# A change to a kernel

A Trainium2 kernel in raw Bass. Each change is traced through the code before it is run; then its result is given, and at the end why.

## The inputs

From the reference program:

~~~python
D_MODEL = 1024
BATCH = 1
SEQ = 256
DEPTH = 1
MEM_LEN = 256
HEAD_DIM = 64
N_HEADS = D_MODEL // HEAD_DIM
N_KV_GROUPS = 4
HEADS_PER_GROUP = N_HEADS // N_KV_GROUPS
CMP_BLOCK = 32
CMP_STRIDE = 16
SEL_BLOCK = 64
SEL_TOP_N = 16
WINDOW = 512
Q_BLOCK = 128
SEL_Q_CHUNK = 16
CONV_CH = D_MODEL
CONV_WIDTH = 31
X_HEADS = 4
X_HEAD_DIM = D_MODEL // X_HEADS
D_FF = int(math.ceil(8 * D_MODEL / 3 / 256)) * 256
REL_BUCKETS = 32
REL_MAX_DIST = 128
EPS = 1e-6
SPLIT_SIZES = (
    2 * CONV_CH,
    N_HEADS * HEAD_DIM,
    N_KV_GROUPS * HEAD_DIM,
    N_KV_GROUPS * HEAD_DIM,
    N_KV_GROUPS * HEAD_DIM,
    N_KV_GROUPS * HEAD_DIM,
    N_KV_GROUPS * HEAD_DIM,
    N_KV_GROUPS * HEAD_DIM,
    3 * N_HEADS,
    D_MODEL,
    D_MODEL,
)
N_IN = sum(SPLIT_SIZES)
SPLIT_POINTS = tuple(int(v) for v in np.cumsum(SPLIT_SIZES)[:-1])
D_MIX = D_MODEL
D_A = D_MIX // 2
D_B = D_MIX - D_A
A_GROUPS = 8
A_GROUP_DIM = D_A // A_GROUPS
CHUNK = 128
B_HEADS = 8
N_KEYS = 128
def setup_inputs(seed=0):
    out = dict(first_inputs(seed))
    for name, value in second_inputs(seed + 1).items():
        if name != "x":
            out[name + "_2"] = value
    return out
def setup_inputs(seed=0):
    import zlib
    import numpy as np
    out = dict(_drawn_inputs(seed))
    spreads = {}
    factors = {'norm_mix_g': 3.104,
     'conv_ln_g': 2.726,
     'norm_x_g': 6.649,
     'ln_v_g_2': 10.55,
     'ln_v_b_2': 9.861,
     'b_spatial_2': 10.412,
     'out_norm_a_g_2': 10.774,
     'out_norm_b_g_2': 10.305,
     'norm2_g_2': 9.936,
     'final_norm_g_2': 8.178,
     'conv_dw_b': 3.234,
     'conv_ln_b': 4.726,
     'norm_ffn_g': 4.305}
    for name, (base, spread) in spreads.items():
        noise = np.random.default_rng([zlib.crc32(name.encode()), seed]).standard_normal(out[name].shape)
        drawn = base * np.exp(spread * noise) if base else spread * noise
        out[name] = __import__('jax').numpy.asarray(drawn.astype(out[name].dtype))
    for name, factor in factors.items():
        out[name] = (out[name] * factor).astype(out[name].dtype)
    return out
~~~

## The kernel

This version passes the check below. Parts that the changes do not touch are left out, as marked.

~~~python
from contextlib import ExitStack
import math
import numpy as np
import concourse.bass as bass
from concourse import mybir
F32 = mybir.dt.float32
F32R = mybir.dt.float32r
BF16 = mybir.dt.bfloat16
U32 = mybir.dt.uint32
ALU = mybir.AluOpType
ACT = mybir.ActivationFunctionType
AX = mybir.AxisListType.X
P = 128
S = 256
TT = S // P
D = 1024
KC = D // P
RING = 4
EPS = 1e-6
FAR = 1e30
MIN_CEILING = 1e29
G, R, HD = 4, 4, 64
NH = G * R
# ... lines 24 to 28 left out
H2, HD2 = 8, 64
# ... lines 30 to 44 left out
(G_MIX, G_X, G_FFN, G_FINAL, G_NORM1, G_NORM2, CONV_B, CONV_LNG, CONV_LNB, G_OUT2, G_BOTH) = range(11)
def build(nc, stream, xT_d, memT_d, cols_d, dw_d, onehot_d, relb_d, pos_d, w1_d, w2_d, ident_d, iota_d,
          lnv_d, rope_d, wsT_d, bs_d, lc_d, skT_d, fg_d, out_d):
    ctx = ExitStack()
    with ctx:
        def sb(name, shape, dt=F32):
            return ctx.enter_context(nc.sbuf_tensor(name, shape, dt))
        def sem(name):
            return ctx.enter_context(nc.semaphore(name))
# ... lines 54 to 57 left out
        a_hi, a_lo = a_parts[:, :, 0, :], a_parts[:, :, 1, :]
# ... lines 59 to 61 left out
        ident = sb("ident", [P, P])
        ones = sb("ones_mean", [P, P])
        std = sb("std", [P, S])
# ... lines 65 to 67 left out
        eps = sb("eps", [P, 1])
        spare = sb("spare", [P, 1])
        mx = sb("row_max", [P, 2, 6])
        sums = sb("row_sum", [P, 2, 6])
        rinv = sb("row_scale", [P, 2, 6])
        def at(offset, *dims):
            n = int(np.prod(dims))
            v = arena[:, offset:offset + n]
            if len(dims) == 2:
                v = v.rearrange("p (a b) -> p a b", a=dims[0])
            elif len(dims) == 3:
                v = v.rearrange("p (a b c) -> p a b c", a=dims[0], b=dims[1])
            elif len(dims) == 4:
                v = v.rearrange("p (a b c d) -> p a b c d", a=dims[0], b=dims[1], c=dims[2])
            return v
        xT = at(0, KC, S)
        hf = at(2048, KC, S)
        sq = at(4096, KC, S)
# ... lines 86 to 91 left out
        bias = at(17408, NH, 384)
# ... lines 93 to 108 left out
        cols = at(32568, 11, KC)
# ... lines 110 to 118 left out
        ua, va = at(6144, TT, 512), at(7168, TT, 512)
        q2, k2, v2 = (at(8192 + 1024 * n, TT, 512) for n in range(3))
        wsT = at(11264, 8, P)
        lnv = at(12288, 2, 512)
        rope = at(13312, TT, 2, 32)
        bs = at(13440, 8)
        stat = at(13448, 32)
        qk2T = at(13824, 2, 4, S)
        lc = at(15872, TT, S)
# ... lines 128 to 134 stand in the diff
        eq = at(16384, 2048).bitcast(BF16).rearrange("p (k j n) -> p k j n", k=2, j=TOPK)
        prod = at(18432, 2048).bitcast(BF16).rearrange("p (k j n) -> p k j n", k=2, j=TOPK)
        steps = at(29072, 1024).bitcast(BF16).rearrange("p (j n) -> p j n", j=TOPK)
        sc = at(20480, TT, 2 * PH, NK)
# ... lines 139 to 155 left out
        std_hot = std[:].rearrange("p (b i) -> p b i", i=NEXP)
        row_hot = [[act_hot[:, j, :] for j in range(TB)], [std_hot[:, 0, :], std_hot[:, 1, :], ident[:], ones[:]]]
# ... lines 158 to 160 left out
        bank = [ctx.enter_context(nc.psum_tensor(f"bank{b}", [P, 512], F32)) for b in range(8)]
# ... lines 162 to 167 left out
        bank_free = [sem(f"bank_free{b}") for b in range(8)]
# ... lines 169 to 182 left out
        opnd_hi = sem("opnd_hi")
# ... lines 184 to 222 left out
        stat_ready = sem("stat_ready")
        stat_std = sem("stat_std")
        ln2 = sem("ln2")
        mixed = sem("mixed")
        roped = sem("roped")
# ... lines 228 to 236 stand in the diff
        ffn_bank = sem("ffn_bank")
        sk_s = sem("sk_s")
        routed = sem("routed")
        route_t = sem("route_t")
# ... lines 241 to 257 left out
        U = FIRST
        (O_MEM, O_MIX, O_XV, O_CONV, O_Y, O_X, O_XO, O_FFN, O_2, O_MIX2, O_PEER, O_EXP) = range(12)
# ... lines 260 to 266 left out
        uses, filled, base = [0] * 8, {}, {}
        def pwout_unit(kind, n):
            return U["pwout"] + PWOUT.index((kind, n))
        def emptied(eng, name):
            b, n = filled[name]
            eng.wait_ge(bank_free[b], n)
        block = ctx.enter_context(nc.Block())
        @block.sync
        def _(sp):
# ... lines 276 to 299 left out
        def _(pe):
            def take(b, name=None):
                if uses[b]:
                    pe.wait_ge(bank_free[b], uses[b])
                uses[b] += 1
                if name is not None:
                    filled[name] = (b, uses[b])
# ... lines 307 to 476 left out
            def nsa_values(pair):
                take(6, ("o", pair))
                o = bank[6]
                both = (2 * pair, 2 * pair + 1)
# ... lines 481 to 483 left out
                for b in range(2):
                    for kt in range(2):
                        for hh in both:
# ... lines 487 to 489 left out
                            pe.matmul(o[r, kt * P:S], vrows[:, kt, v0], pT[:, hh % 2, b, n], start=b == 0 and kt == 0, stop=False,
                                      skip_group_check=True)
                for hh in both:
                    c, r, g, gp = head(hh)
                    pe.matmul(o[r, 0:S], vcmp[0:NCMP, gp, r], pT[0:NCMP, hh % 2, :, 384:512], start=False, stop=True,
                              skip_group_check=True).then_inc(attended, 1)
# ... lines 496 to 680 left out
            for t in range(TT):
                take(4 + t, ("va", t))
            for j in range(3):
                row_unit(U["va"], j, 4, O_2)
            norm_rows(6)
            row_unit(U["va"], 3, 4, O_2)
# ... lines 687 to 689 left out
            def rotated_transposes(n):
                pe.wait_ge(roped, n + 1)
                for half in range(2):
                    take(6 + half, ("qk", n, half))
                    for j in range(2):
                        c = 2 * half + j
                        for t in range(TT):
                            src = (q2, k2)[n][:, t, c * P:(c + 1) * P]
                            m = pe.transpose(bank[6 + half][:, j * S + t * P:j * S + (t + 1) * P], src, ident[:])
                    m.then_inc(qk_t, 1)
            for t in range(TT):
                take(4 + t, ("ua", t))
            row_unit(U["ua"], 0, 4)
            rotated_transposes(0)
            for j in range(1, 4):
                row_unit(U["ua"], j, 4)
# ... lines 706 to 715 stand in the diff
                for h in (2 * pair, 2 * pair + 1):
                    take(4 + h % 2, ("s2", h))
                for t in range(TT):
                    for h in (2 * pair, 2 * pair + 1):
                        r = slice((h % 2) * HD2, (h % 2 + 1) * HD2)
                        m = pe.matmul(bank[4 + h % 2][:, t * S:(t + 1) * S], qk2T[r, 0, pair, t * P:(t + 1) * P], qk2T[r, 1, pair, :],
                                      start=True, stop=True)
                        if t == TT - 1:
                            m.then_inc(s2, 1)
# ... lines 725 to 763 stand in the diff
            scores2(0)
            for t in range(TT):
# ... lines 766 to 783 stand in the diff
                emptied(pe, ("wq2", hp))
                take(b, ("sk", hp))
                for t in range(TT):
                    m = pe.matmul(bank[b][:, t * NK:(t + 1) * NK], qq[:, hp, t * P:(t + 1) * P], skT[:, hp % 2, :],
# ... lines 788 to 792 left out
            for n in range(2 * PH):
# ... lines 794 to 797 left out
                if n == 9:
                    pe.wait_ge(norm_out, 2 * KC)
                    take(7, ("cols", N_PEER))
                    for t in range(TT):
                        m = pe.transpose(bank[7][:, t * P:(t + 1) * P], std[:, t * P:(t + 1) * P], ident[:])
# ... lines 803 to 902 left out
        def _(pool):
            pool.wait_ge(landed[1], 16)
            pool.dma_start(xT, xT_d).then_inc(x_in, 16)
            pool.dma_start(onehot[0:32], onehot_d).then_inc(onehot_in, 16)
            pool.dma_start(relb[0:32], relb_d).then_inc(onehot_in, 16)
            pool.dma_start(cols[:, 0:10, :], cols_d).then_inc(consts_in, 16)
            pool.dma_start(ident[:], ident_d).then_inc(consts_in, 16)
            pool.dma_start(dw, dw_d).then_inc(consts_in, 16)
            pool.memset(ones[:], 1.0 / D).then_inc(init, 1)
            pool.memset(eps[:], EPS).then_inc(init, 1)
# ... lines 913 to 919 left out
            def bias_rows(pair):
                rows = bass.AP(bias_d, 2 * pair * 512 + 1, [[1, P], [512, 2], [1, 384]])
                pool.dma_start(bias[:, 2 * pair:2 * pair + 2, :], rows).then_inc(bias_in[pair % 2], 16)
# ... lines 923 to 941 left out
            for hh in range(NH):
# ... lines 943 to 959 left out
                for pair, after_head in enumerate((1, 3, 9)):
                    if hh == after_head:
                        pool.wait_ge(taps, 2 * (CONV_W - 1) * (pair + 1))
                        if pair == 0:
                            pool.tensor_tensor(csum, cacc[:, 0, :], cacc[:, 1, :], ALU.add).then_inc(csum_seq, 1)
                        else:
                            pool.wait_ge(csum_seq, 2 * pair - 1)
                            pool.tensor_tensor(csum, csum, cacc[:, 2 * pair, :], ALU.add).then_inc(csum_seq, 1)
                            pool.wait_ge(csum_seq, 2 * pair)
                            pool.tensor_tensor(csum, csum, cacc[:, 2 * pair + 1, :], ALU.add).then_inc(csum_seq, 1)
            for h in range(XH):
                pool.wait_ge(xs_rinv, h + 1)
                emptied(pool, ("xs", h))
                for t in range(TT):
                    v = xprob[:, h % 2, t * S:(t + 1) * S]
                    ins = pool.tensor_scalar(v, v, rinv[:, h % 2, t:t + 1], 1.0, ALU.mult, ALU.mult)
                ins.then_inc(xs_scaled, 1)
            pool.wait_ge(norm_sum, 3)
            for dst, src in ((wsT, wsT_d), (rope, rope_d), (bs, bs_d), (lc, lc_d), (skT, skT_d), (iota, iota_d)):
                pool.dma_start(dst, src).then_inc(const2_in, 16)
# ... lines 980 to 985 stand in the diff
                emptied(pool, ("route", t))
            for n in range(BLOCKS):
                q = n % 2
                if n >= 2:
                    pool.wait_ge(wall_ps, n - 1)
                for j in range(TB):
                    token = slice(n * TB + j, n * TB + j + 1)
# ... lines 993 to 995 left out
            pool.dma_start(fg, fg_d.to_broadcast([P, D])).then_inc(fg_in, 16)
        @block.scalar
        def _(act):
            rounded, seq = [0], [0]
            def hi(u, slot):
# ... lines 1001 to 1004 left out
                act.activation(dst, raw[:, slot, :], ACT.Copy).then_inc(hi_ready, 1)
            def hi_to(n):
                for u in range(rounded[0], min(n, UNITS)):
                    hi(u, u % RING)
                rounded[0] = max(rounded[0], n)
            def after(ins):
                ins.then_inc(act_seq, 1)
                seq[0] += 1
                act.wait_ge(act_seq, seq[0])
# ... lines 1014 to 1016 left out
            def copy_cols(name, n, dst, scale=1.0, func=ACT.Copy):
                from_unit(U[name] + n)
                b, _ = filled[(name, n)]
                act.activation(dst, bank[b][:, 0:S], func, scale=scale).then_inc(bank_free[b], 1)
            def copy_rows(name, first, dst, scale=1.0, func=ACT.Copy):
                from_unit(first + 3)
                for t in range(TT):
                    b, _ = filled[(name, t)]
                    act.activation(dst[t], bank[b][:, :], func, scale=scale).then_inc(bank_free[b], 1)
            def norm(k, b=3):
                act.wait_ge(norm_sum, k + 1)
                act.activation(std[:], bank[b][:, 0:S], ACT.Sqrt, bias=eps[:, 0:1]).then_inc(bank_free[b], 1)
            def sqrt_ahead():
                act.activation(spare[:], eps[:], ACT.Sqrt)
            def squares(c):
                act.activation(sq[:, c, :], xT[:, c, :], ACT.Square).then_inc(norm_sq, 1)
# ... lines 1033 to 1037 left out
            def operand(k, source, ready):
                hi_to(FIRST_USE[k] + RING - 2)
                for c in range(KC):
# ... lines 1041 to 1045 left out
                    act.activation(a_hi[:, c, :], source(c), ACT.Copy).then_inc(opnd_hi, 1)
# ... lines 1047 to 1049 left out
            def row_std(v, n):
                act.wait_ge(stat_ready, n)
                act.activation(v, v, ACT.Sqrt, bias=eps[:, 0:1]).then_inc(stat_std, 1)
            for half in range(2):
                act.wait_ge(mem_in[half], 16)
                for c in range(half * KC // 2, (half + 1) * KC // 2):
                    act.activation(a_hi[:, c, :], hf[:, c, :], ACT.Copy).then_inc(opnd_hi, 1)
                if half == 0:
                    act.wait_ge(landed[0], 16)
                    act.activation(w_hi[:, 0, 0:D // 2], raw[:, 0, 0:D // 2], ACT.Copy).then_inc(first_half_hi, 1)
                    act.activation(w_hi[:, 0, D // 2:D], raw[:, 0, D // 2:D], ACT.Copy).then_inc(hi_ready, 1)
# ... lines 1061 to 1063 left out
            for j in range(8):
# ... lines 1065 to 1067 left out
                if j == 1:
                    act.wait_ge(x_in, 16)
                    act.activation(sq, xT, ACT.Square).then_inc(norm_sq, 1)
                if j == 2:
                    act.wait_ge(brow_done, 1)
                    act.activation(brow[0:NH, S:2 * S], bank[2][0:NH, 0:S], ACT.Copy, scale=-1.0).then_inc(bank_free[2], 1)
# ... lines 1074 to 1081 left out
            for j in range(KC):
# ... lines 1083 to 1085 left out
                b, _ = filled[("uconv", 2 * j + 1)]
# ... lines 1087 to 1129 left out
            b, _ = filled[("gates", "rows")]
# ... lines 1131 to 1134 left out
            b, _ = filled[("gates", "turned")]
# ... lines 1136 to 1152 left out
            def nsa_out(pair):
                act.wait_ge(attended, 2 * pair + 2)
                b, _ = filled[("o", pair)]
# ... lines 1156 to 1183 left out
            act.activation(std[:], bank[1][:, 0:S], ACT.Sqrt, bias=eps[:, 0:1]).then_inc(bank_free[1], 1)
            hi_to(U["xv"] + 3 + RING)
            for c in range(KC):
                act.wait_ge(conv_ln, c + 1)
                act.activation(sq[:, c, :], hf[:, c, :], ACT.Silu, bias=cols[:, CONV_LNB, c:c + 1]).then_inc(conv_act, 1)
            copy_rows("xv0", U["xv"], [vx[:, t, 0:512] for t in range(TT)])
            for j in range(4):
# ... lines 1191 to 1193 left out
                for c in (2 * j, 2 * j + 1):
                    act.wait_ge(conv_act, c + 1)
                    act.activation(a_hi[:, c, :], sq[:, c, :], ACT.Copy).then_inc(opnd_hi, 1)
            copy_rows("xv1", U["xv"] + 4, [vx[:, t, 512:1024] for t in range(TT)])
            for i, (kind, n) in enumerate(PWOUT):
                hi_to(U["pwout"] + i + RING)
                if kind == 1 and n + 2 < KC or i == 1 or i == 2:
# ... lines 1201 to 1204 left out
                    act.activation(h_hi[:, k % 2, :], hf[:, k, :], ACT.Copy).then_inc(opnd_hi, 1)
            def tail_operand(name, k, gain, released):
                act.wait_ge(unit_done, FIRST_USE[k] - 1)
                for c in range(KC):
# ... lines 1209 to 1211 left out
                    act.activation(a_hi[:, c, :], xT[:, c, :], ACT.Copy, scale=cols[:, gain, c:c + 1]).then_inc(opnd_hi, 1)
# ... lines 1213 to 1215 left out
            def x_exp(h):
# ... lines 1217 to 1220 left out
                for t in range(TT):
                    ins = act.activation(xprob[:, s, t * S:(t + 1) * S], bank[6][:, t * S:(t + 1) * S], ACT.Exp,
                                         bias=mx[:, s, t:t + 1], scale=-1.0, accum_out=sums[:, s, t:t + 1])
                ins.then_inc(bank_free[6], 1)
            def x_copy(h):
# ... lines 1226 to 1228 left out
                act.activation(xpT[:, h % 2, :], bank[7][:, :], ACT.Copy).then_inc(bank_free[7], 1)
            def x_hi(h):
                for k in range(2):
# ... lines 1232 to 1234 left out
                    act.activation(dst[:, c, :], bank[(4 if h else 2) + k][:, 0:S], ACT.Copy).then_inc(opnd_hi, 1)
# ... lines 1236 to 1266 left out
            def ffn_hi(par, f):
                act.wait_ge(ffn_prod, f + 1)
                act.activation(h_hi[:, par, :], act2[:, par, :], ACT.Copy).then_inc(hid_hi, 1)
# ... lines 1270 to 1296 left out
            b, _ = filled["rows"]
            act.activation(std[0:2, :], bank[b][0:2, 0:S], ACT.Copy).then_inc(bank_free[b], 1)
            sqrt_ahead()
            hi_to(U["va"] + 2 + RING)
            pcol, pcolq = stat[:, 24:26], stat[:, 26:28]
            act.wait_ge(col_sum, 1)
            act.wait_ge(col_std, 1)
            act.activation(pcol, pcol, ACT.Sqrt).then_inc(col_std, 1)
            act.wait_ge(norm_sum, N_2 + 1)
            act.activation(std[:], bank[7][:, 0:S], ACT.Sqrt, bias=eps[:, 0:1], scale=float(D)).then_inc(bank_free[7], 1)
            act.wait_ge(col_std, 4)
            def copy_scaled(name, dst, col, func=ACT.Copy):
                from_unit(U[name] + 3)
                for t in range(TT):
                    b, _ = filled[(name, t)]
                    act.activation(dst[:, t, :], bank[b][:, :], func, scale=col[:, t:t + 1]).then_inc(bank_free[b], 1)
            hi_to(U["q2"] + RING)
            copy_scaled("va", va, pcol, ACT.Gelu_apprx_tanh)
            hi_to(U["q2"] + 3 + RING)
            row_std(stat[:, 0:4].rearrange("p (t a) -> p t a", a=2)[:, :, 1], TT)
            copy_scaled("q2", q2, pcolq)
            copy_scaled("k2", k2, pcol)
            def rotated_copies(n):
                for half in range(2):
                    act.wait_ge(qk_t, 2 * n + half + 1)
                    act.activation(qk2T[:, n, 2 * half:2 * half + 2, :].rearrange("p a b -> p (a b)"), bank[6 + half][:, :],
                                   ACT.Copy).then_inc(bank_free[6 + half], 1)
            rotated_copies(0)
# ... lines 1325 to 1364 stand in the diff
            def subkey_copy(hp):
                act.wait_ge(sk_s, hp + 1)
                b, _ = filled[("sk", hp)]
                act.activation(sc[:, :, hp, :], bank[b][:, 0:S].rearrange("p (t k) -> p t k", t=TT), ACT.Copy)\
                   .then_inc(bank_free[b], 1)
            for j in range(2 * PH):
# ... lines 1371 to 1375 left out
                if j == 9:
                    act.wait_ge(col_sum, 2)
                    act.activation(rcol, bank[7][:, 0:S:P], ACT.Copy).then_inc(bank_free[7], 1)
# ... lines 1379 to 1394 left out
            for t in range(TT):
                act.activation(pick[:, 2, t, :], pick[:, 2, t, :], ACT.Exp, scale=rcol[:, t:t + 1]).then_inc(c_exp, 1)
# ... lines 1397 to 1424 left out
            def late_halves(n):
# ... lines 1426 to 1431 left out
                act.activation(routeT[:, n % 2, 0:gated], b[:, S:S + gated], ACT.Copy).then_inc(tile_half, 1)
# ... lines 1433 to 1476 left out
            after(act.activation(rinv[:, 1, 0:1], eps[:, 0:1], ACT.Sqrt))
            def fin_squares(t):
                for half in range(2):
                    act.wait_ge(fin_bank, 2 * t + half + 1)
                    ins = act.activation(fsq[:, t, half * 512:(half + 1) * 512], bank[2 * t + half][:, :], ACT.Square,
# ... lines 1482 to 1488 stand in the diff
            fin_squares(1)
            fin_std(1)
        @block.vector
        def _(dve):
            split_done, seq = [0], [0]
            def lo(u, slot):
                dve.wait_ge(hi_ready, u + 1)
                n = 1 if isinstance(u, int) and u in WHOLE else D
                dve.tensor_tensor(w_lo[:, slot, 0:n], raw[:, slot, 0:n], (raw if n == 1 else w_hi)[:, slot, 0:n].bitcast(F32), ALU.subtract)\
                   .then_inc(lo_ready, 1)
            def lo_to(n):
                for u in range(split_done[0], min(n, UNITS)):
                    lo(u, u % RING)
                split_done[0] = max(split_done[0], n)
            def after(ins):
                ins.then_inc(dve_seq, 1)
                seq[0] += 1
                dve.wait_ge(dve_seq, seq[0])
# ... lines 1507 to 1509 left out
            def rstd(b_name):
                emptied(dve, b_name)
                after(dve.reciprocal(std[:], std[:]))
# ... lines 1513 to 1519 left out
            def operand_rest(k, source, chunks=range(KC)):
                if k != O_MIX:
                    lo_to(FIRST_USE[k] + RING - 2)
                for c in chunks:
                    dve.wait_ge(opnd_hi, KC * k + c + 1)
# ... lines 1525 to 1528 left out
            def residual(name):
                for j in range(KC):
                    from_unit(U[name] + j)
                    b, _ = filled[(name, j)]
                    dve.tensor_tensor(xT[:, j, :], bank[b][:, 0:S], xT[:, j, :], ALU.add).then_inc(bank_free[b], 1)
                for j in range(KC):
                    emptied(dve, (name, j))
            for half in range(2):
                for c in range(half * KC // 2, (half + 1) * KC // 2):
                    dve.wait_ge(opnd_hi, c + 1)
                    dve.tensor_tensor(a_lo[:, c, :], hf[:, c, :], a_hi[:, c, :].bitcast(F32), ALU.subtract).then_inc(opnd_ready, 1)
# ... lines 1540 to 1563 left out
            def glu(j):
                dve.wait_ge(unit_done, U["uconv"] + 2 * j + 2)
                emptied(dve, ("uconv", 2 * j + 1))
                b, _ = filled[("uconv", 2 * j)]
# ... lines 1568 to 1612 left out
            def nsa_scale(hh):
# ... lines 1614 to 1617 left out
                dve.reciprocal(rinv[:, s, :], rinv[:, s, :]).then_inc(scale_ready, 1)
# ... lines 1619 to 1690 left out
            def mixed_chunk(j):
# ... lines 1692 to 1694 left out
                b, _ = filled[("pw", j)]
# ... lines 1696 to 1738 left out
            def x_evict(j):
                from_unit(U["xq"] + j)
                b, _ = filled[("xq", j)]
                dve.scalar_tensor_tensor(qT[:, j, :], bank[b][:, 0:S], -XHD ** -0.5, std[:], ALU.mult, ALU.mult)\
                   .then_inc(bank_free[b], 1)
            def x_max(h):
                s = h % 2
                dve.wait_ge(xs, h + 1)
                dve.tensor_reduce(mx[:, s, 0:TT], bank[6][:, :].rearrange("p (a b) -> p a b", a=TT), AX, ALU.min).then_inc(xs_max, 1)
            def x_inverse(h):
# ... lines 1749 to 1751 left out
                dve.reciprocal(rinv[:, h % 2, 0:TT], sums[:, h % 2, 0:TT]).then_inc(xs_rinv, 1)
            def x_lo(h):
                for k in range(2):
                    c = 2 * h + k
                    dve.wait_ge(opnd_hi, KC * O_XO + c + 1)
# ... lines 1757 to 1793 left out
            def ffn_gate(u, par, f, n):
# ... lines 1795 to 1799 left out
                dve.tensor_tensor(act2[:, par, :], gate[:, par, :], act2[:, par, :], ALU.mult).then_inc(ffn_prod, 1)
# ... lines 1801 to 1832 left out
            b, _ = filled[("cols", N_2)]
            dve.tensor_tensor(pcol, bank[6][:, 1:2 * TT:2], pcol, ALU.add).then_inc(bank_free[b], 1)
            emptied(dve, ("cols", N_2))
            dve.tensor_copy(stat[:, 28:30], pcol).then_inc(col_std, 1)
            dve.wait_ge(col_std, 2)
            dve.reciprocal(pcol, pcol).then_inc(col_std, 1)
            dve.wait_ge(col_std, 3)
            dve.tensor_scalar(pcolq, pcol, -HD2 ** -0.5, None, ALU.mult).then_inc(col_std, 1)
# ... lines 1841 to 1843 left out
            for t in range(TT):
                emptied(dve, ("va", t))
                after(dve.bn_stats(stat[:, 8 + 6 * t:14 + 6 * t], va[:, t, :]))
                dve.bn_aggr(stat[:, 2 * t:2 * t + 2], stat[:, 8 + 6 * t:14 + 6 * t]).then_inc(stat_ready, 1)
            lo_to(U["q2"] + 2 + RING)
            var = stat[:, 0:4].rearrange("p (t a) -> p t a", a=2)[:, :, 1]
            dve.wait_ge(stat_std, 1)
            after(dve.reciprocal(var, var))
            for t in range(TT):
# ... lines 1853 to 1857 left out
                dve.tensor_tensor(va[:, t, :], va[:, t, :], lnv[:, 1, :], ALU.add).then_inc(ln2, 1)
            dve.wait_ge(const2_in, 96)
            def rotate(name, rows, t):
# ... lines 1861 to 1863 left out
                ca = tmpA[:, t, :].rearrange("p (h a b) -> p h a b", a=2, b=32)
                sa = tmpB[:, t, :].rearrange("p (h a b) -> p h a b", a=2, b=32)
                for k, dst in enumerate((tmpA, tmpB)):
                    ins = dve.tensor_tensor(dst[:, t, :].rearrange("p (a b) -> p a b", b=32), x3,
                                            rope[:, t, k, :].unsqueeze(1).to_broadcast([P, 16, 32]), ALU.mult)
                after(ins)
                after(dve.tensor_tensor(xh[:, :, 0, :], ca[:, :, 0, :], sa[:, :, 1, :], ALU.subtract))
                ins = dve.tensor_tensor(xh[:, :, 1, :], ca[:, :, 1, :], sa[:, :, 0, :], ALU.add)
                if t == 0:
                    after(ins)
                else:
                    ins.then_inc(roped, 1)
            for name, rows, beside in (("q2", q2, "k2"), ("k2", k2, "ua")):
                lo_to(U[beside] + RING)
                rotate(name, rows, 0)
                lo_to(U[beside] + 1 + RING)
                rotate(name, rows, 1)
# ... lines 1881 to 1959 stand in the diff
                after(dve.max(values[:, 0:8], x))
                dve.max_index(places[:, 0:8], values[:, 0:8], x)
                after(dve.match_replace(spare, values[:, 0:8], x, -3.4e38))
                after(dve.max(values[:, 8:16], spare))
                after(dve.max_index(places[:, 8:16], values[:, 8:16], spare))
# ... lines 1965 to 1980 left out
            after(ins)
# ... lines 1982 to 1988 left out
            dve.tensor_tensor(pick[:, 2, :, :].rearrange("p t (h k) -> p (t h) k", k=TOPK), cval,
                              cval[:, :, 0:1].to_broadcast([P, TT * PH, TOPK]), ALU.subtract).then_inc(c_sub, 1)
# ... lines 1991 to 1997 left out
            def lookups(t):
# ... lines 1999 to 2010 left out
                for k in range(2):
                    ins = dve.tensor_tensor(pick[:, k, t, :].rearrange("p (h a) -> p a h", h=PH),
# ... lines 2013 to 2024 left out
            for t in range(TT):
                w3 = pick[:, 2, t, :].rearrange("p (h k) -> p h k", k=TOPK)
                ins = dve.tensor_tensor(w3, w3, psm[:, t * PH:(t + 1) * PH].unsqueeze(2).to_broadcast([P, PH, TOPK]), ALU.mult)
# ... lines 2028 to 2046 left out
            def sum_tile(n):
# ... lines 2048 to 2053 left out
                dve.tensor_tensor(v, b[:, 0:gated], v, ALU.add).then_inc(bank_free[4 + n % 2], 1)
            def gate_tile(n):
# ... lines 2056 to 2059 left out
                dve.tensor_tensor(v, routeT[:, q, 0:gated], v, ALU.mult).then_inc(late_gated, 1)
            def hidden_lo(n, par):
                dve.wait_ge(ehid_hi, n + 1)
                dve.tensor_tensor(h_lo[:, par, :], wall[:, bass.ds(n, 1), :].rearrange("p a t -> p (a t)"),
                                  h_hi[:, par, :].bitcast(F32), ALU.subtract).then_inc(ehid_ready, 1)
# ... lines 2065 to 2090 left out
                hidden_lo(n + 1, (n + 1) % 2)
                if u0 + n + 3 < UNITS:
                    lo(u0 + n + 3, (u0 + n + 3) % RING)
            dve.wait_ge(fg_in, 16)
# ... lines 2095 to 2101 stand in the diff
                    dve.scalar_tensor_tensor(fin[:, t, n0], bank[2 * t + half][:, :], rinv[:, 0, t:t + 1], fg[:, n0], ALU.mult, ALU.mult)\
                       .then_inc(fin_out, 1)
def c_units(w):
    k, n = w.shape
# ... lines 2106 to 2108 left out
def chunks(v):
# ... lines 2110 to 2115 left out
def kernel(**inputs):
# ... lines 2117 to 2146 left out
    cols = np.stack([chunks(v)[:, :, 0] for v in (
# ... lines 2148 to 2155 left out
    lc = np.where(seen > 0, -np.log(np.maximum(seen, 1)), FAR).astype(np.float32).reshape(TT, P, S).transpose(1, 0, 2)
# ... lines 2157 to 2159 left out
    host = {
# ... lines 2161 to 2163 left out
        "ident": np.eye(P, dtype=np.float32), "iota": np.tile(np.arange(P, dtype=np.float32), (P, 1)),
# ... lines 2165 to 2177 left out
~~~

## The check

Each version is built for the chip and then run in the instruction-level simulator with its race detector on. The run must end, and the outputs must be finite and agree with the reference within bounds. A version can fail by a data race, a semaphore race, a deadlock, NaN or inf, wrong values, a read of memory that it has not written, or a refusal by the build. The simulator fills memory that was never written with NaN and refuses most reads of bytes that still belong to an earlier tile.

## Change 1, to the kernel above

~~~diff
--- before.py
+++ after.py
@@ -128,7 +128,8 @@
         mix = at(16384, 2, TT, 512)
         tmpA = at(18432, TT, 512)
         tmpB = at(19456, TT, 512)
-        prob2 = at(20480, 2, 512)
+        prob2 = at(25600, 4, 512)
+        turned = at(17408, 4, S)
         pT2 = at(21504, 8, 512)
         rinv8 = at(13480, 8, 2)
         qq = at(16384, 2 * PH, S)
@@ -228,9 +229,15 @@
         qk_t = sem("qk_t")
         s2 = sem("s2")
         s2_exp = sem("s2_exp")
+        s2_rinv = sem("s2_rinv")
+        s2_scaled = sem("s2_scaled")
         p2t = sem("p2t")
         o2 = sem("o2")
         mix_ready = sem("mix_ready")
+        mix_sq = sem("mix_sq")
+        mix_sum = sem("mix_sum")
+        mix_std = sem("mix_std")
+        mix_normed = sem("mix_normed")
         mix_t = sem("mix_t")
         mix_split = sem("mix_split")
         wout2_bank = sem("wout2_bank")
@@ -706,10 +713,11 @@
             rotated_transposes(1)
             pe.wait_ge(ln2, TT)
             pe.wait_ge(const2_in, 96)
-            for t in range(TT):
-                take(t, ("mixed", t))
-                for g in range(8):
-                    m = pe.matmul(bank[t][:, g * 64:(g + 1) * 64], wsT[:, g, :], va[:, t, g * 64:(g + 1) * 64], start=True, stop=True)
+            for half in range(2):
+                take(half, ("mixed", half))
+                for j in range(4):
+                    g = 4 * half + j
+                    m = pe.matmul(bank[half][:, j * P:(j + 1) * P], wsT[:, g, :], va[:, :, g * 64:(g + 1) * 64], start=True, stop=True)
                 m.then_inc(mixed, 1)
             drained(6, 7)
             def scores2(pair):
@@ -725,39 +733,45 @@
             def transposes2(pair):
                 for h in (2 * pair, 2 * pair + 1):
                     b = 6 + h % 2
-                    pe.wait_ge(s2_exp, h + 1)
+                    pe.wait_ge(s2_scaled, h + 1)
                     take(b, ("p2t", h))
                     for kt in range(2):
                         for t in range(TT):
                             m = pe.transpose(bank[b][:, kt * S + t * P:kt * S + (t + 1) * P],
-                                             prob2[:, h % 2, t * S + kt * P:t * S + (kt + 1) * P], ident[:])
+                                             prob2[:, h % 4, t * S + kt * P:t * S + (kt + 1) * P], ident[:])
                     m.then_inc(p2t, 1)
-            def values2(h):
-                b, n = 4 + h // 4, h % 4
-                emptied(pe, ("p2t", h))
-                if h == 0:
+            def values2(pair):
+                b, both = 4 + pair // 2, (2 * pair, 2 * pair + 1)
+                for h in both:
+                    emptied(pe, ("p2t", h))
+                if pair == 0:
                     for t in range(TT):
                         emptied(pe, ("v2", t))
-                if n == 0:
-                    take(b, ("o2", h // 4))
-                for t in range(TT):
-                    o = slice(t * S + n * HD2, t * S + (n + 1) * HD2)
-                    for kt in range(2):
-                        m = pe.matmul(bank[b][:, o], pT2[:, h, kt * S + t * P:kt * S + (t + 1) * P],
-                                      v2[:, kt, h * HD2:(h + 1) * HD2], start=kt == 0, stop=kt == 1)
-                if n == 3:
-                    m.then_inc(o2, 1)
-            def mix_transposes(half):
-                pe.wait_ge(mix_ready, TT * (half + 1))
+                if pair % 2 == 0:
+                    take(b, ("o2", pair // 2))
+                o = slice((pair % 2) * S, (pair % 2 + 1) * S)
+                for kt in range(2):
+                    for h in both:
+                        r = slice((h % 2) * HD2, (h % 2 + 1) * HD2)
+                        m = pe.matmul(bank[b][r, o], v2[:, kt, h * HD2:(h + 1) * HD2], pT2[:, h, kt * S:(kt + 1) * S],
+                                      start=kt == 0, stop=kt == 1, skip_group_check=True)
+                m.then_inc(o2, 1)
+            def mix_transposes():
+                pe.wait_ge(mix_ready, TT)
                 drained(6, 7)
-                if half:
-                    pe.wait_ge(mix_split, 4)
                 for c in range(4):
                     for t in range(TT):
                         m = pe.transpose(bank[6 + c // 2][:, (c % 2) * S + t * P:(c % 2) * S + (t + 1) * P],
-                                         mix[:, half, t, c * P:(c + 1) * P], ident[:])
+                                         mix[:, 0, t, c * P:(c + 1) * P], ident[:])
                     if c % 2:
                         m.then_inc(mix_t, 1)
+            def mix_norm():
+                pe.wait_ge(mix_split, 4)
+                take(6, "mix_sum")
+                for c in range(4):
+                    pe.wait_ge(mix_sq, c + 1)
+                    m = pe.matmul(bank[6][:, 0:S], ones[:], sq[:, c, :], start=c == 0, stop=c == 3)
+                m.then_inc(mix_sum, 1)
             def mix_out(n):
                 pe.wait_ge(mix_split, n + 1)
                 rows_out(U["wout2"] + n, n, a_hi[:, n, :], a_lo[:, n, :], "wout2", wout2_bank)
@@ -766,18 +780,19 @@
                 take(2 + t, ("v2", t))
             for j in range(4):
                 row_unit(U["v2"], j, 2)
+                if j:
+                    transposes2(j - 1)
                 if j < 3:
                     scores2(j + 1)
-                transposes2(j)
-            for h in range(5):
-                values2(h)
-            mix_transposes(0)
-            for h in range(5, 8):
-                values2(h)
-            for n in range(3):
-                mix_out(n)
-            mix_transposes(1)
-            for n in range(3, 8):
+            values2(0)
+            values2(1)
+            transposes2(3)
+            values2(2)
+            values2(3)
+            mix_transposes()
+            mix_out(0)
+            mix_norm()
+            for n in range(1, 8):
                 mix_out(n)
             def subkey_scores(hp):
                 b = 6 + hp % 2
@@ -980,6 +995,13 @@
             for n in range(2):
                 pool.dma_start(lnv[:, n, :], lnv_d[n:n + 1, :].to_broadcast([P, 512])).then_inc(lnv_in, 16)
             pool.wait_ge(const2_in, 96)
+            for h in range(H2):
+                pool.wait_ge(s2_rinv, h + 1)
+                pool.wait_ge(s2_exp, h + 1)
+                for t in range(TT):
+                    v = prob2[:, h % 4, t * S:(t + 1) * S]
+                    ins = pool.tensor_scalar(v, v, rinv8[:, h, t:t + 1], 1.0, ALU.mult, ALU.mult)
+                ins.then_inc(s2_scaled, 1)
             pool.wait_ge(col_sum, 2)
             pool.tensor_copy(steps, iota[:, 0:TOPK].unsqueeze(2).to_broadcast([P, TOPK, P])).then_inc(steps_built, 1)
             for t in range(TT):
@@ -1325,40 +1347,60 @@
             copy_scaled("ua", ua, pcol, ACT.Gelu_apprx_tanh)
             rotated_copies(1)
             def exp2(h):
-                s = h % 2
+                s, k = h % 2, 2 * (h // 2 % 2)
                 emptied(act, ("s2", h))
                 for t in range(TT):
-                    v = prob2[:, s, t * S:(t + 1) * S]
-                    ins = act.activation(v, v, ACT.Exp, bias=mx[:, s, t:t + 1], scale=-1.0, accum_out=sums[:, s, t:t + 1])
+                    v = prob2[:, h % 4, t * S:(t + 1) * S]
+                    ins = act.activation(v, v, ACT.Exp, bias=mx[:, s, k + t:k + t + 1], scale=-1.0, accum_out=sums[:, s, k + t:k + t + 1])
                 ins.then_inc(s2_exp, 1)
             def probs_copy(h):
                 b = 6 + h % 2
                 act.wait_ge(p2t, h + 1)
                 act.activation(pT2[:, h, :], bank[b][:, :], ACT.Copy).then_inc(bank_free[b], 1)
-            def mix_hi(half):
-                for c in range(4):
-                    k = 4 * half + c
-                    act.wait_ge(mix_t, 2 * half + c // 2 + 1)
-                    act.activation(a_hi[:, k, :], bank[6 + c // 2][:, (c % 2) * S:(c % 2 + 1) * S], ACT.Copy,
+            def mix_hi():
+                for k in range(4):
+                    act.wait_ge(mix_t, k // 2 + 1)
+                    act.activation(a_hi[:, k, :], bank[6 + k // 2][:, (k % 2) * S:(k % 2 + 1) * S], ACT.Copy,
                                    scale=cols[:, G_OUT2, k:k + 1]).then_inc(opnd_hi, 1)
+            def value_squares(c):
+                act.wait_ge(o2, c + 1)
+                act.activation(sq[:, c, :], bank[4 + c // 2][:, (c % 2) * S:(c % 2 + 1) * S], ACT.Square, scale=2.0 ** 0.5)\
+                   .then_inc(mix_sq, 1)
             exp2(0)
             exp2(1)
-            for j in range(3):
-                hi_to(U["v2"] + j + 1 + RING)
+            hi_to(U["v2"] + 1 + RING)
+            exp2(2)
+            exp2(3)
+            for j in range(2):
+                hi_to(U["v2"] + j + 2 + RING)
                 for h in (2 * j, 2 * j + 1):
                     probs_copy(h)
-                for h in (2 * j + 2, 2 * j + 3):
+                for h in (2 * j + 4, 2 * j + 5):
                     exp2(h)
             copy_scaled("v2", v2, pcol)
+            probs_copy(4)
+            probs_copy(5)
+            row_std(stat[:, 4:6], TT + 1)
+            value_squares(0)
             probs_copy(6)
             probs_copy(7)
-            row_std(stat[:, 4:6], TT + 1)
+            value_squares(1)
             hi_to(U["v2"] + 4 + RING)
-            mix_hi(0)
+            value_squares(2)
+            value_squares(3)
+            mix_hi()
             hi_to(U["wout2"] + 1 + RING)
-            row_std(stat[:, 6:8], TT + 2)
+            act.wait_ge(mix_sum, 1)
+            b, _ = filled["mix_sum"]
+            act.activation(std[:], bank[b][:, 0:S], ACT.Sqrt, bias=eps[:, 0:1]).then_inc(bank_free[b], 1)
+            hi_to(U["wout2"] + 2 + RING)
+            for c in range(4):
+                if c % 2:
+                    emptied(act, ("o2", c // 2))
+                else:
+                    act.wait_ge(mix_normed, c // 2 + 1)
+                act.activation(a_hi[:, 4 + c, :], turned[:, c, :], ACT.Copy).then_inc(opnd_hi, 1)
             hi_to(U["wout2"] + 3 + RING)
-            mix_hi(1)
             hi_to(U["wq2"] + RING - 1)
             tail_operand("wout2", O_PEER, G_NORM2, KC - 1)
             rcol = sums[:, 1, 0:TT]
@@ -1482,7 +1524,7 @@
                                          accum_out=sums[:, t, half:half + 1])
                 ins.then_inc(fin_sq, 1)
             def fin_std(t):
-                act.wait_ge(stat_ready, TT + 3 + t)
+                act.wait_ge(stat_ready, TT + 2 + t)
                 act.activation(rinv[:, 0, t:t + 1], rinv[:, 0, t:t + 1], ACT.Sqrt, bias=eps[:, 0:1], scale=1.0 / D).then_inc(stat_std, 1)
             fin_squares(0)
             fin_std(0)
@@ -1881,79 +1923,78 @@
                 lo_to(U[beside] + 2 + RING)
                 lo_to(U[beside] + 3 + RING)
             def bias2(h):
-                s = h % 2
+                s, k = h % 2, 2 * (h // 2 % 2)
                 dve.wait_ge(s2, h + 1)
-                if h >= 2:
-                    dve.wait_ge(p2t, h - 1)
+                if h >= 4:
+                    dve.wait_ge(p2t, h - 3)
                 for t in range(TT):
-                    ins = dve.tensor_tensor_reduce(prob2[:, s, t * S:(t + 1) * S], bank[4 + s][:, t * S:(t + 1) * S], lc[:, t, :],
-                                                   1.0, 3e38, ALU.add, ALU.min, mx[:, s, t:t + 1])
+                    ins = dve.tensor_tensor_reduce(prob2[:, h % 4, t * S:(t + 1) * S], bank[4 + s][:, t * S:(t + 1) * S], lc[:, t, :],
+                                                   1.0, 3e38, ALU.add, ALU.min, mx[:, s, k + t:k + t + 1])
                 ins.then_inc(bank_free[4 + s], 1)
             def inverse_sums(h):
+                k = 2 * (h // 2 % 2)
                 dve.wait_ge(s2_exp, h + 1)
-                after(dve.reciprocal(rinv8[:, h, :], sums[:, h % 2, 0:TT]))
-            def values_scaled(four):
-                b = 4 + four
-                dve.wait_ge(o2, four + 1)
+                dve.reciprocal(rinv8[:, h, :], sums[:, h % 2, k:k + TT]).then_inc(s2_rinv, 1)
+            def spatial_gate(half):
+                dve.wait_ge(mixed, half + 1)
+                for j in range(4):
+                    g = 4 * half + j
+                    g0 = slice(g * 64, (g + 1) * 64)
+                    ins = dve.scalar_tensor_tensor(mix[:, 0, :, g0], bank[half][:, j * P:(j + 1) * P].rearrange("p (t d) -> p t d", t=TT),
+                                                   bs[:, g:g + 1], ua[:, :, g0], ALU.add, ALU.mult)
+                ins.then_inc(bank_free[half], 1)
+            def mix_squares():
                 for t in range(TT):
-                    ins = dve.tensor_tensor(mix[:, 1, t, four * S:(four + 1) * S].rearrange("p (h d) -> p h d", d=HD2),
-                                            bank[b][:, t * S:(t + 1) * S].rearrange("p (h d) -> p h d", d=HD2),
-                                            rinv8[:, 4 * four:4 * four + 4, t].unsqueeze(2).to_broadcast([P, 4, HD2]), ALU.mult)
-                ins.then_inc(bank_free[b], 1)
-                emptied(dve, ("o2", four))
-            def spatial_gate(t):
+                    after(dve.tensor_tensor_reduce(tmpA[:, t, :], mix[:, 0, t, :], mix[:, 0, t, :], 1.0 / 512, 0.0, ALU.mult,
+                                                   ALU.add, stat[:, 4 + t:5 + t]))
+                dve.tensor_copy(stat[:, 20:21], stat[:, 5:6]).then_inc(stat_ready, 1)
+            def mix_scaled():
+                dve.wait_ge(stat_std, 2)
+                after(dve.reciprocal(stat[:, 4:6], stat[:, 4:6]))
+                for t in range(TT):
+                    dve.tensor_scalar(mix[:, 0, t, :], mix[:, 0, t, :], stat[:, 4 + t:5 + t], None, ALU.mult).then_inc(mix_ready, 1)
+            def mix_lo():
+                for k in range(4):
+                    dve.wait_ge(opnd_hi, KC * O_MIX2 + (k // 2 + 1) * 2)
+                    dve.scalar_tensor_tensor(a_lo[:, k, :], bank[6 + k // 2][:, (k % 2) * S:(k % 2 + 1) * S], cols[:, G_OUT2, k:k + 1],
+                                             a_hi[:, k, :].bitcast(F32), ALU.mult, ALU.subtract).then_inc(mix_split, 1)
+            def final_scaled(chunks):
+                for c in chunks:
+                    dve.scalar_tensor_tensor(xT[:, c, :], xT[:, c, :], cols[:, G_FINAL, c:c + 1], std[:], ALU.mult, ALU.mult)
+            for t in range(TT):
                 emptied(dve, ("ua", t))
-                dve.wait_ge(mixed, t + 1)
-                for g in range(8):
-                    g0 = slice(g * 64, (g + 1) * 64)
-                    ins = dve.scalar_tensor_tensor(mix[:, 0, t, g0], bank[t][:, g0], bs[:, g:g + 1], ua[:, t, g0],
-                                                   ALU.add, ALU.mult)
-                ins.then_inc(bank_free[t], 1)
-                emptied(dve, ("mixed", t))
-            def mix_squares(half):
-                for t in range(TT):
-                    n = 4 + 2 * half + t
-                    after(dve.tensor_tensor_reduce(tmpA[:, t, :], mix[:, half, t, :], mix[:, half, t, :], 1.0 / 512, 0.0, ALU.mult,
-                                                   ALU.add, stat[:, n:n + 1]))
-                dve.tensor_copy(stat[:, 20 + half:21 + half], stat[:, 5 + 2 * half:6 + 2 * half]).then_inc(stat_ready, 1)
-            def mix_scaled(half):
-                dve.wait_ge(stat_std, 2 + half)
-                after(dve.reciprocal(stat[:, 4 + 2 * half:6 + 2 * half], stat[:, 4 + 2 * half:6 + 2 * half]))
-                for t in range(TT):
-                    dve.tensor_scalar(mix[:, half, t, :], mix[:, half, t, :], stat[:, 4 + 2 * half + t:5 + 2 * half + t], None, ALU.mult)\
-                       .then_inc(mix_ready, 1)
-            def mix_lo(half):
-                for c in range(4):
-                    k = 4 * half + c
-                    dve.wait_ge(opnd_hi, KC * O_MIX2 + (k // 2 + 1) * 2)
-                    dve.scalar_tensor_tensor(a_lo[:, k, :], bank[6 + c // 2][:, (c % 2) * S:(c % 2 + 1) * S], cols[:, G_OUT2, k:k + 1],
-                                             a_hi[:, k, :].bitcast(F32), ALU.mult, ALU.subtract).then_inc(mix_split, 1)
-            spatial_gate(0)
             bias2(0)
             bias2(1)
+            spatial_gate(0)
             spatial_gate(1)
-            for j in range(4):
+            for half in range(2):
+                emptied(dve, ("mixed", half))
+            inverse_sums(0)
+            inverse_sums(1)
+            for j in range(3):
                 lo_to(U["v2"] + j + RING)
-                for h in (2 * j, 2 * j + 1):
-                    inverse_sums(h)
-                if j < 3:
-                    for h in (2 * j + 2, 2 * j + 3):
-                        bias2(h)
-                for c in (2 * j, 2 * j + 1):
-                    dve.scalar_tensor_tensor(xT[:, c, :], xT[:, c, :], cols[:, G_FINAL, c:c + 1], std[:], ALU.mult, ALU.mult)
+                bias2(2 * j + 2)
+                bias2(2 * j + 3)
                 if j == 0:
-                    mix_squares(0)
-            mix_scaled(0)
-            values_scaled(0)
+                    mix_squares()
+                final_scaled(range(3 * j, min(3 * j + 3, KC)))
+                inverse_sums(2 * j + 2)
+                inverse_sums(2 * j + 3)
+            lo_to(U["v2"] + 3 + RING)
+            mix_scaled()
             lo_to(U["wout2"] + RING)
-            mix_lo(0)
-            values_scaled(1)
-            mix_squares(1)
+            mix_lo()
             lo_to(U["wout2"] + 1 + RING)
-            mix_scaled(1)
+            rstd("mix_sum")
+            for c in range(4):
+                b = 4 + c // 2
+                dve.scalar_tensor_tensor(turned[:, c, :], bank[b][:, (c % 2) * S:(c % 2 + 1) * S], cols[:, G_OUT2, 4 + c:5 + c], std[:],
+                                         ALU.mult, ALU.mult).then_inc(bank_free[b] if c % 2 else mix_normed, 1)
             lo_to(U["wout2"] + 2 + RING)
+            for c in range(4):
+                dve.wait_ge(opnd_hi, KC * O_MIX2 + 4 + c + 1)
+                dve.tensor_tensor(a_lo[:, 4 + c, :], turned[:, c, :], a_hi[:, 4 + c, :].bitcast(F32), ALU.subtract).then_inc(mix_split, 1)
             lo_to(U["wout2"] + 3 + RING)
-            mix_lo(1)
             tail_rest("wout2", wout2_bank, O_PEER, G_NORM2)
             after(dve.tensor_copy(iota_k[:], iota))
             def top16(x, values, places, spare):
@@ -2095,7 +2136,7 @@
             for t in range(TT):
                 dve.wait_ge(fin_sq, t + 1)
                 dve.tensor_tensor(rinv[:, 0, t:t + 1], sums[:, t, 0:1], sums[:, t, 1:2], ALU.add).then_inc(stat_ready, 1)
-                dve.wait_ge(stat_std, 4 + t)
+                dve.wait_ge(stat_std, 3 + t)
                 after(dve.reciprocal(rinv[:, 0, t:t + 1], rinv[:, 0, t:t + 1]))
                 for half in range(2):
                     n0 = slice(half * 512, (half + 1) * 512)
~~~

### Trace

1. Hunks in order.
- `prob2` moves to 25600 with four slots. `turned` appears at 17408.
- Semaphores `s2_rinv`, `s2_scaled`, `mix_sq`, `mix_sum`, `mix_std`, `mix_normed` are added.
- PE: the `mixed` product is split by groups over banks 0 and 1. `transposes2` waits on `s2_scaled`. `values2` works per pair, output transposed, in banks 4 and 5, with one `o2` increment per pair. `mix_norm` uses bank 6. The issue order changes.
- Pool: scales `prob2` by `rinv8`.
- ACT: `exp2` with slots `k`, `value_squares`, `mix_hi` for four chunks, a new std, and copies of `turned`. `fin_std` thresholds drop by one.
- DVE: `bias2`, `inverse_sums`, `spatial_gate`, `final_scaled`, the `turned` product and its split. The `stat_std` threshold drops to `3 + t`.

2. Spaces. `prob2` covers 25600 to 27648 and `pT2` covers 21504 to 25600, so they touch without overlap. `turned` covers 17408 to 18432, which is the old `mix[:, 1]`; `tmpA` starts at 18432. Other arena names near 25600 are in left-out lines, so nothing rests on them.

3. Does the four-slot ring for `prob2`, `mx` and `sums` hold? h=0,1 give k=0, h=2,3 give k=2, h=4 returns to k=0, and `k + t` reaches 3 of 6. `bias2(4)` waits `p2t` >= 1. That needs transposes of head 0, which wait `s2_scaled` >= 1, which waits `s2_exp` >= 1. The old probabilities and `mx` are therefore consumed. `exp2(4)` overwrites `sums` only after `bias2(4)`, which DVE issues after `inverse_sums(0)`. The Trainium skill's PSUM page states that the VectorE queue is strict FIFO. h=7 waits `p2t` >= 4, the same pattern.

4. Pool operands. `tensor_scalar` reads and writes `prob2` and reads `rinv8`, all SBUF. Both producers are awaited by `s2_rinv` and `s2_exp`. Closed.

5. Can the five streams block one another? DVE j=0 does bias 2,3, and their `exp2` stands on ACT after `hi_to(U["v2"] + 1 + RING)`, which needs v2 unit 0; PE runs that unit before `scores2(1)`. PE j=1 transposes heads 0,1, already scaled. PE j=2 takes bank 6 after `probs_copy(0)` and bank 4 after `bias2(4)`. PE j=3 transposes heads 4,5. `values2(0)` waits for `copy_scaled("v2")`, which precedes `probs_copy(4)`. `transposes2(3)` needs bank 6 from `probs_copy(4)` and `inverse_sums(6)`, `(7)`. ACT's `value_squares(0)` needs `o2` >= 1, which comes before `transposes2(3)`. No cycle appears.

6. Counts. `stat_ready`: 2 from va, 1 from `mix_squares`, then final sums reach 4 and 5; `fin_std` waits TT+2+t = 4, 5. `stat_std`: va 1, mix 2, final 3 and 4. `bank_free[4]` and `[5]` rise once each, at c=1 and c=3; `mix_normed` rises at c=0 and c=2. ACT waits `mix_normed` 1, bank 4, `mix_normed` 2, bank 5. All agree.

7. Values. `ones` is 1/1024, the squares carry scale sqrt 2, so the sum is 2/1024 = 1/512 over 512 features. `values2` contracts key partitions of `v2` with `pT2[:, h, kt*S:...]`, giving [64 features, 256 queries]; the two heads go to partitions 0 to 63 and 64 to 127. Their start flags touch different quadrants. For pair 1 the start clears bits in bank 4, but pair 0 is finished there and only data remains. The gains use chunks 4 to 7. Correct.

8. `spatial_gate`: bank `half` holds four groups of (t, 64); the view and `ua[:, :, g0]` are both [P, 2, 64]. `emptied` follows before `mix_squares` reads. DVE reads only one PSUM tensor per instruction. Closed.

9. `std` reuse: DVE's `final_scaled` covers 0-2, 3-5, 6-7 before `mix_lo`; PE's `mix_norm` waits `mix_split` >= 4 and ACT waits `mix_sum`, so the rewrite is ordered. `sq` chunks 0 to 3 were last read by the earlier norm, whose sum ACT awaited.

10. Who is in bank 4 when ACT squares it? PE issues `values2(0)` then `values2(1)`. For pair 0, b = 4 + 0 = 4, columns 0:256; for pair 1, b = 4 + 1//2 = 4, columns 256:512. Only `if pair % 2 == 0` takes the bank. `m.then_inc(o2, 1)` fires after each pair.
ACT's `value_squares(0)` waits `act.wait_ge(o2, 1)` and reads `bank[4][:, 0:256]`. At that moment pair 1's four matmuls may be writing bank 4 on all four quadrants.

11. Does another wait order the two? `values2(1)` waits only for `("p2t", 2)` and `("p2t", 3)`, freed by copies in ACT's j=1 trip. ACT before the square has `probs_copy(4)`, `(5)`, which wait `p2t` 5 and 6 from transposes issued before `values2(0)`, and `row_std`, which waits `stat_ready` 3. None follows `values2(1)`. Pair 3 repeats it: `value_squares(2)` waits `o2` >= 3 and reads bank 5 columns 0:256 while `values2(3)` may write columns 256:512; the ACT instructions before it wait for `o2` 2 and a weight unit only. `value_squares(1)` and `(3)` are safe.

12. Is disjointness of columns enough? The Trainium skill's PSUM page says a TensorE write and a ScalarE read in one bank and quadrant collide even at disjoint columns, and that guarding must go by bank and quadrant. The removed code raised `o2` only at `n == 3`, a full bank. The kept wait `(k // 2 + 1) * 2` in `mix_lo` likewise holds DVE until ACT has finished a whole bank.

13. Weighing: steps 3 to 9 close. The unordered pair in steps 10 and 11 exists in bank 4 and again in bank 5, and is the first fault met. What stays open is whether the detector judges PSUM by bank or by bytes; by bytes the version would get through. The forecast is a bank conflict between PE writes and ACT's `value_squares`.

Verdict before the run: it fails with a data race (chance of passing: 35 in 100).

### Result

The version failed with a data race.

~~~text
PsumBankConflict: PSUM bank conflict (core 0): Activation READ(bank4) and the earlier PE WRITE(bank4) both use PSUM bank 4, partitions 0-31, and nothing orders them: the earlier instruction is PE instruction #4501 and engine Activation is only synchronized with PE instructions through #4498.
Prior Instruction I-4421 :  PE Matmult out=[dt.float32@bank4_set+256:[[512, 64], [1, 256]]] in=[dt.float32@arena_set+22784:[[32768, 128], [1, 256]], dt.float32@arena_set+10880:[[32768, 128], [1, 64]]] start_tensor_calc=False stop_tensor_calc=True tile_size=(128, 64) tile_position=(0, 0) 
Current Instruction I-7679 : ACT Activation wait:S[o2]>=1 out=[dt.float32@arena_set+4096:[[32768, 128], [1, 256]]] in=[dt.float32@bank4_set:[[512, 128], [1, 256]], 0, 1.4142135623730951, 0] func=ActivationFunctionType.Square  update:S[mix_sq]++1
~~~

## Trying a fix

Steps 10 and 11 found this. The ACT read waiting `o2>=1` is `value_squares(0)`; the PE write at `bank4_set+256` is `values2(1)`. This repair holds both squares of a bank until its second pair is done; step 11's bank 5 case gets the same wait.

~~~diff
--- before.py
+++ after.py
@@ -1364,5 +1364,5 @@
                                    scale=cols[:, G_OUT2, k:k + 1]).then_inc(opnd_hi, 1)
             def value_squares(c):
-                act.wait_ge(o2, c + 1)
+                act.wait_ge(o2, 2 * (c // 2 + 1))
                 act.activation(sq[:, c, :], bank[4 + c // 2][:, (c % 2) * S:(c % 2 + 1) * S], ACT.Square, scale=2.0 ** 0.5)\
                    .then_inc(mix_sq, 1)
~~~

The waits become 2, 2, 4, 4, so PE has finished a whole bank before ACT reads it. The new risk is a deadlock. `values2(1)` precedes `transposes2(3)` and needs only copies that ACT has already issued, and `values2(3)` needs `probs_copy(6)` and `probs_copy(7)`, which stand before `value_squares(2)`. No cycle appears. A later fault at 25600 or in left-out lines could still have been hidden by this one. Chance of passing: 86 in 100.

The patched version passed the check.

The run confirms that the patch cures the fault: the check passes with both squares of a bank waiting for its second pair. The bank 5 wait was not tested alone, and the patched version was not run on a chip. It gives up the overlap of the first square in each bank with the second pair's matmuls. Raising `o2` once per bank, with waits of `c // 2 + 1`, would be another place.

## Why change 1 failed

The rule is the PSUM page's of the Trainium skill: two engines are kept apart by bank and quadrant, not by column. Before the change, `o2` rose only at `n == 3`, after the last head of a bank, so its one reader, DVE, met a finished bank. On a chip the harm would come whenever the accesses overlap: `PSUM_COLLISION` and wrong read data, disjoint columns included.

The trace in hindsight. The forecast was right. Steps 10 and 11 decided it. One phrase in step 11 is false: the ACT instructions before `value_squares(2)` "wait for `o2` 2 and a weight unit only". `probs_copy(6)` and `probs_copy(7)` also wait for `p2t` 7 and 8. Those transposes are issued before `values2(2)`, so the bank 5 finding stands by reading, though no run showed it; the patched version removes it by waiting for `o2` >= 4. Step 9's claim about the last reader of `sq`, and those of steps 5 and 11 about weight units, rested partly on left-out lines. The result settles step 13's doubt: between two engines in PSUM the detector judges by bank and partitions, not by bytes.

To carry over. When a change gives one PSUM bank's completion semaphore an increment per part instead of per bank, check that every ScalarE or VectorE access is ordered against each matmul into that bank and quadrant, even where the columns differ: either the access waits for the matmul, or the matmul waits for the access.
